# A change to a kernel

A Trainium2 kernel in raw Bass. Each change is traced through the code before it is run; then its result is given, and at the end why.

## The inputs

From the reference program:

~~~python
D_MODEL = 1024
BATCH = 1
SEQ = 2048
DEPTH = 1
EPS = 1e-6
HEAD_DIM = 64
GLA_HEADS = 4
GLA_DK = 48
GLA_DV = 96
GLA_WIDTH = GLA_HEADS * GLA_DV
GLA_GATE_RANK = 16
GLA_GATE_TEMP = 16.0
GLA_CHUNK = 64
LRU_WIDTH = 256
LRU_BLOCKS = 8
LRU_BLOCK = LRU_WIDTH // LRU_BLOCKS
LRU_C = 8.0
LRU_CONV = 4
SWA_HEADS = 6
SWA_WIDTH = SWA_HEADS * HEAD_DIM
DILATED_PATTERNS = ((128, 1), (512, 4), (2048, 16))
SWA_BLOCK = 128
ROPE_THETA = 500000.0
ROPE_DIM = HEAD_DIM // 4
MIX_WIDTH = GLA_WIDTH + LRU_WIDTH + SWA_WIDTH
FFN_DIM = 2816
FFN_CONV = 3
IN_SPLITS = (GLA_HEADS * GLA_DK, GLA_HEADS * GLA_DK, GLA_WIDTH, GLA_WIDTH, GLA_GATE_RANK,
             LRU_WIDTH, LRU_WIDTH, SWA_WIDTH, SWA_WIDTH, SWA_WIDTH)
IN_COLS = sum(IN_SPLITS)
kernel_name = 'hymba_style_gla_rglru_dilated_swa_trunk'
_drawn_inputs = setup_inputs
def setup_inputs(seed: int = 0) -> dict:
    key = jax.random.key(seed)
    ks = jax.random.split(key, 22)
    a0 = jax.random.uniform(ks[12], (DEPTH, LRU_WIDTH), jnp.float32, minval=0.9, maxval=0.999)
    a_base = a0 ** (1.0 / LRU_C)
    lru_lambda = jnp.log(a_base) - jnp.log1p(-a_base)
    return {
        'x': jax.random.normal(ks[0], (BATCH, SEQ, D_MODEL), jnp.float32),
        'norm_mix': _gain(ks[1], (DEPTH, D_MODEL)),
        'w_in': _normal(ks[2], (DEPTH, D_MODEL, IN_COLS), D_MODEL ** -0.5),
        'gla_w_gate': _normal(ks[3], (DEPTH, GLA_GATE_RANK, GLA_HEADS * GLA_DK), GLA_GATE_RANK ** -0.5),
        'gla_b_gate': _normal(ks[4], (DEPTH, GLA_HEADS * GLA_DK), 0.1),
        'gla_norm': _gain(ks[5], (DEPTH, GLA_DV)),
        'lru_conv_w': _normal(ks[6], (DEPTH, LRU_CONV, LRU_WIDTH), LRU_CONV ** -0.5),
        'lru_conv_b': _normal(ks[7], (DEPTH, LRU_WIDTH), 0.02),
        'lru_w_a': _normal(ks[8], (DEPTH, LRU_BLOCKS, LRU_BLOCK, LRU_BLOCK), LRU_BLOCK ** -0.5),
        'lru_b_a': _normal(ks[9], (DEPTH, LRU_WIDTH), 0.1),
        'lru_w_x': _normal(ks[10], (DEPTH, LRU_BLOCKS, LRU_BLOCK, LRU_BLOCK), LRU_BLOCK ** -0.5),
        'lru_b_x': _normal(ks[11], (DEPTH, LRU_WIDTH), 0.1),
        'lru_lambda': lru_lambda,
        'lru_norm': _gain(ks[13], (DEPTH, LRU_WIDTH)),
        'swa_norm': _gain(ks[14], (DEPTH, SWA_WIDTH)),
        'w_out': _normal(ks[15], (DEPTH, MIX_WIDTH, D_MODEL), MIX_WIDTH ** -0.5),
        'norm_ffn': _gain(ks[16], (DEPTH, D_MODEL)),
        'ffn_w_up': _normal(ks[17], (DEPTH, D_MODEL, 2 * FFN_DIM), D_MODEL ** -0.5),
        'ffn_conv_w': _normal(ks[18], (DEPTH, FFN_CONV, 2 * FFN_DIM), FFN_CONV ** -0.5),
        'ffn_conv_b': _normal(ks[19], (DEPTH, 2 * FFN_DIM), 0.02),
        'ffn_w_down': _normal(ks[20], (DEPTH, FFN_DIM, D_MODEL), FFN_DIM ** -0.5),
        'norm_final': _gain(ks[21], (D_MODEL,)),
    }
def setup_inputs(seed=0):
    import zlib
    import numpy as np
    out = dict(_drawn_inputs(seed))
    spreads = {}
    factors = {'gla_b_gate': 4.209, 'lru_b_a': 5.98, 'lru_b_x': 4.622, 'ffn_conv_b': 4.633}
    for name, (base, spread) in spreads.items():
        noise = np.random.default_rng([zlib.crc32(name.encode()), seed]).standard_normal(out[name].shape)
        drawn = base * np.exp(spread * noise) if base else spread * noise
        out[name] = __import__('jax').numpy.asarray(drawn.astype(out[name].dtype))
    for name, factor in factors.items():
        out[name] = (out[name] * factor).astype(out[name].dtype)
    return out
~~~

## The kernel

This version passes the check below. Parts that the changes do not touch are left out, as marked.

~~~python
from contextlib import ExitStack
import numpy as np
import concourse.bass as bass
from concourse import mybir
F32 = mybir.dt.float32
F32R = mybir.dt.float32r
BF16 = mybir.dt.bfloat16
ALU = mybir.AluOpType
ACT = mybir.ActivationFunctionType
AX = mybir.AxisListType
P = 128
D = 1024
KT = D // P
S = 2048
NB = 512
BLOCKS = S // NB
# ... lines 17 to 24 left out
CH = 128
# ... lines 26 to 35 left out
FIRST = 2 * BLOCKS
LR_AT = [12 + 7 * b for b in range(BLOCKS)]
GL_AT = [45 + 11 * c // 4 for c in range(CHUNKS)]
# ... lines 39 to 45 stand in the diff
    nc.clear_and_free_semaphores(used)
    nc.all_engine_barrier()
def product(pe, out, w_hi, w_lo, x_hi, x_lo, x_ready=None):
# ... lines 49 to 60 left out
def mixer_front(nc, x_t, norm_gain, w_tiles, rope, proj_t, gate_w, gate_b, chunk_starts, causal, ident, gla_gain, lr_consts, lr_gate_w, mix_t,
                stored, first_in, qk_first, idb, ident_bf, mask, masks):
    with ExitStack() as ctx:
        used = []
        ctx.callback(free_semaphores, nc, used)
        def sb(name, shape, dt=F32):
            return ctx.enter_context(nc.sbuf_tensor(name, shape, dt))
# ... lines 68 to 74 left out
        w_raw = sb("ip_w_raw", [P, KT, P])
        staged = sb("ip_staged", [P, 2, NB])
# ... lines 77 to 87 stand in the diff
        q_in = placed("gl_q_in", [P, 2, GP, CH], 0)
        k_in = placed("gl_k_in", [P, 2, GP, CH], 2048)
# ... lines 90 to 106 left out
        keep = placed("gl_keep", [P, 2, CH], 30208, mybir.dt.uint32)
# ... lines 108 to 140 left out
        square_ready = sem("ip_square_ready")
# ... lines 142 to 148 left out
        w_ready = sem("ip_w_ready")
# ... lines 150 to 238 left out
        def add_squares(engine, b, odd):
            for k in range(KT // 2):
                n = KT // 2 * b + k
                engine.wait_ge(square_ready, 2 * n + odd + 1)
# ... lines 243 to 252 left out
        def _(sp):
            for p in range(2):
                sp.sem_inc(stored[p], 16)
            def load_weights(t):
                if t > 0:
                    sp.wait_ge(w_ready, t)
                sp.dma_start(w_raw[:, :, :], w_tiles[t]).then_inc(w_loaded, 16)
            def load_x(b):
                if b >= 2:
                    sp.wait_ge(x_ready, KT * (b - 1))
                    sp.wait_ge(square_ready, KT * (b - 1))
# ... lines 264 to 347 left out
            sp.dma_start(gain[:, :], norm_gain).then_inc(gain_in, 16)
# ... lines 349 to 432 left out
        def _(act):
# ... lines 434 to 445 left out
            def square_x(b):
                for k in range(KT):
# ... lines 448 to 450 left out
                    act.activation(squares[:, n % 3, :], x_in[:, b % 2, k, :], ACT.Square).then_inc(square_ready, 1)
# ... lines 452 to 502 left out
            def lr_std(b):
                act.wait_ge(lr_sums_done, b + 1)
                act.wait_ge(lr_h_ready, LT * (b + 1))
                act.activation(lr_rstd[:, :], banks[6][:, :], ACT.Sqrt, bias=eps[:, :], scale=1.0 / LW).then_inc(lr_std_ready, 1)
# ... lines 507 to 554 left out
            def gl_std(j):
# ... lines 556 to 558 left out
                act.activation(gl_rstd[:, j % 4, :], ss[:, j % 4, :], ACT.Ln, bias=eps[:, :], scale=1.0 / DV).then_inc(ln_ready, 1)
# ... lines 560 to 610 left out
        def _(dve):
            dve.sem_inc(bank_free, 8)
            dve.memset(ones[:, :], 1.0).then_inc(consts_ready, 1)
            dve.memset(eps[:, :], EPS).then_inc(consts_ready, 1)
            def weights_low(t, p):
                dve.wait_ge(w_hi_ready, t + 1)
                dve.tensor_tensor(w_lo[:, p, :, :], w_raw[:, :, :], w_hi[:, p, :, :].bitcast(F32),
                                  ALU.subtract).then_inc(w_ready, 1)
# ... lines 619 to 841 left out
        def _(pe):
            pe.wait_ge(consts_ready, 2)
            def project(n):
                t, b = place(n)
                p = t % 2
                if n < FIRST:
                    if b == 0:
                        pe.wait_ge(w_ready, t + 1)
# ... lines 850 to 854 left out
                else:
                    if b == 0:
                        pe.wait_ge(w_ready, t + 1)
# ... lines 858 to 982 left out
GROUPS = HEADS // 2
# ... lines 984 to 1005 left out
def dilated_attention(nc, proj_t, ident, swa_gain, v_scratch, o_scratch, mix_t, w_down, s_t,
                      proj_stored, first_in, qk_first, idb, mask, w_slabs, w_loaded, w_first_loaded, mix_loaded, out_stored, w_raw, mix_in, w_first, mix_fifth, mix_even_hi):
    with ExitStack() as ctx:
        used = []
        ctx.callback(free_semaphores, nc, used)
        def sb(name, shape, dt=F32):
            return ctx.enter_context(nc.sbuf_tensor("at_" + name, shape, dt))
# ... lines 1013 to 1017 left out
        gain = sb("gain", [P, GROUPS])
        eps = sb("eps", [P, 1])
# ... lines 1020 to 1136 left out
        def _(sp):
# ... lines 1138 to 1181 left out
            def load_first_of_projection():
# ... lines 1183 to 1188 left out
                sp.dma_start(mix_fifth[:, :], mix_t[4, :, blk(0)]).then_inc(mix_loaded[4], 16)
# ... lines 1190 to 1197 left out
            sp.dma_start(gain[:, :], swa_gain).then_inc(gain_in, 16)
# ... lines 1199 to 1302 left out
        def _(act):
# ... lines 1304 to 1338 left out
            def norm(i):
# ... lines 1340 to 1347 left out
                act.activation(ss[:, i % 2, :], ss[:, i % 2, :], ACT.Ln, bias=eps[:, :], scale=1.0 / CW).then_inc(ln_ready, 1)
# ... lines 1349 to 1352 left out
            for j in range(TURNS + 5):
# ... lines 1354 to 1368 left out
                if j == TURNS:
                    act.wait_ge(w_first_loaded, 16)
                    act.activation(w_first[:, 0, :, :], w_raw[:, 0, :, 0:P], ACT.Copy).then_inc(first_hi_ready, 1)
# ... lines 1372 to 1376 left out
        def _(dve):
            dve.memset(eps[:, :], EPS).then_inc(cleared, 1)
# ... lines 1379 to 1419 left out
            def take_outputs(i):
# ... lines 1421 to 1427 left out
                dve.tensor_tensor(out[:, b % 2, :, r::4], v_bank[:, 0:CW].rearrange("p (g i) -> p g i", g=GROUPS),
                                  gain[:, :].unsqueeze(2).to_broadcast([P, GROUPS, SPAN]), ALU.mult).then_inc(out_ready, 1)
# ... lines 1430 to 1569 left out
def shape_constants():
# ... lines 1571 to 1577 left out
    for head in range(2):
        lo = slice(head * HD, head * HD + rot // 2)
        hi = slice(head * HD + rot // 2, head * HD + rot)
        rope[lo, 0] = rope[hi, 0] = np.cos(angle)
        rope[lo, 1], rope[hi, 1] = -np.sin(angle), np.sin(angle)
# ... lines 1583 to 1594 left out
OUT_SLABS = KT // 2
HALVES = 2
HALF = S // HALVES
HB = HALF // NB
TAPS = 3
OC = KT // 2
KP = PAIRS // 2
# ... lines 1602 to 1610 stand in the diff
    with ExitStack() as ctx:
        used = []
        ctx.callback(free_semaphores, nc, used)
        def sb(name, shape, dt=F32):
            return ctx.enter_context(nc.sbuf_tensor("op_" + name, shape, dt))
# ... lines 1616 to 1634 stand in the diff
        consts_ready = sem("consts_ready")
        second_hi_ready = sem("second_hi_ready")
        second_ready = sem("second_ready")
        w_hi_ready = sem("w_hi_ready")
        w_ready = sem("w_ready")
# ... lines 1640 to 1644 left out
        square_ready = sem("square_ready")
# ... lines 1646 to 1654 left out
        h_stored = [sem(f"h_stored{o}") for o in range(7)]
        block = ctx.enter_context(nc.Block())
        xs = [x_first[:, :, :], x_second[:, :, :], x_third[:, :, :], x_first[:, :, :]]
        def blk(b):
            return slice(b * NB, (b + 1) * NB)
        def mix_at(n):
            return mix_fifth[:, :] if n == 4 else mix_in[:, n % RING, :]
# ... lines 1662 to 1667 left out
        def _(sp):
            def load_weights(n):
                sp.wait_ge(w_ready, n - 1)
# ... lines 1671 to 1679 left out
            def load_x(b):
                if b == 3:
                    sp.wait_ge(h_stored[T1], 16)
                    sp.wait_ge(h_stored[T4], 16)
                if b == 2:
                    sp.wait_ge(product_done, 2)
                    sp.wait_ge(mix_ready, 5)
# ... lines 1687 to 1701 stand in the diff
                sp.wait_ge(done, count)
                sp.dma_start(h_t[o], at).then_inc(h_stored[o], 16)
# ... lines 1704 to 1708 left out
            sp.dma_start(gain[:, :], norm_gain).then_inc(gain_in, 16)
            load_mix(1)
            load_x(2)
            for b in range(BLOCKS):
                sp.wait_ge(added, KT * (b + 1))
                sp.dma_start(x2_t[:, :, blk(b)], xs[b]).then_inc(x2_stored, 16)
                if b == 0:
                    load_mix(2)
                if b == 1:
# ... lines 1718 to 1723 stand in the diff
                    store_h(T2, xs[1][:, KH:, :], t_ready, 3 * KH)
                    store_h(T4, xs[0][:, KH:, :], t_ready, 4 * KH)
# ... lines 1726 to 1729 left out
        def _(act):
# ... lines 1731 to 1744 left out
            def square(b):
                for k in range(KT):
                    n = KT * b + k
                    act.wait_ge(added, n + 1)
# ... lines 1749 to 1755 stand in the diff
                for i in range(KH):
                    act.activation(h_hi[:, i, :], h_raw[:, B00, i, :], ACT.Copy).then_inc(h_hi_ready, 1)
                act.wait_ge(slab_in[0], 16)
                act.activation(slot[:, 0, :], slab[:, 0, 0, :], ACT.Copy).then_inc(h_hi_ready, 1)
            def root(b):
                act.wait_ge(sum_done, b + 1)
                act.activation(rstd[:, blk(b)], sum_bank[:, :], ACT.Ln, bias=eps[:, :], scale=1.0 / D).then_inc(std_ready, 1)
# ... lines 1763 to 1772 left out
            for n in range(2, OUT_SLABS):
# ... lines 1774 to 1782 left out
                square(b)
        @block.gpsimd
# ... lines 1785 to 1790 stand in the diff
                pool.tensor_tensor(slab[:, 0, 2, :], slab[:, 0, 0, :], slab[:, 0, 2, :], ALU.subtract)
# ... lines 1792 to 1798 stand in the diff
                        pool.wait_ge(summed, n)
                        ins = pool.tensor_tensor(total[:, b % 2, :], total[:, b % 2, :], squares[:, n % 2, :], ALU.add)
                    else:
# ... lines 1802 to 1806 left out
        def _(dve):
            dve.memset(ones[:, :], 1.0).then_inc(consts_ready, 1)
            dve.memset(eps[:, :], EPS).then_inc(consts_ready, 1)
# ... lines 1810 to 1813 left out
            def weights_low(n):
                dve.wait_ge(w_hi_ready, n + 1)
                at = slice(n * 2 * P, (n + 1) * 2 * P if n else P)
                dve.tensor_tensor(w_lo[:, :, at], w_raw[:, n % 2, :, :] if n else w_raw[:, 0, :, 0:P], w_hi[:, :, at].bitcast(F32),
                                  ALU.subtract).then_inc(w_ready, 1)
# ... lines 1819 to 1831 left out
            for n in range(2, OUT_SLABS):
                weights_low(n)
            def norm(b, k):
                if b == 0 and k == 0:
                    dve.wait_ge(gain_in, 16)
                if k == 0:
                    dve.wait_ge(rstd_ready, b + 1)
                    dve.wait_ge(x2_stored, 16 * (b + 1))
                dve.scalar_tensor_tensor(out=xs[b][:, k, :], in0=xs[b][:, k, :], scalar=gain[:, k:k + 1], in1=rstd[:, blk(b)],
                                         op0=ALU.mult, op1=ALU.mult).then_inc(normed, 1)
            def combine(o, k):
                first, second = xs[0], xs[1]
                if o == T1:
                    if k == 0:
                        dve.wait_ge(normed, 2 * KT)
                        dve.wait_ge(h_stored[B00], 16)
                    ins = dve.tensor_tensor(first[:, k, :], second[:, k, :], first[:, k, :], ALU.subtract)
                elif o == T3:
                    dve.wait_ge(t_ready, k + 1)
                    ins = dve.tensor_tensor(second[:, k, :], second[:, KH + k, :], second[:, k, :], ALU.subtract)
                elif o == T2:
                    if k == 0:
                        dve.wait_ge(h_stored[B11], 16)
                    dve.wait_ge(t_ready, KH + k + 1)
                    ins = dve.tensor_tensor(second[:, KH + k, :], second[:, KH + k, :], first[:, k, :], ALU.subtract)
                else:
                    if k == 0:
                        dve.wait_ge(h_stored[B10], 16)
# ... lines 1860 to 1862 left out
            def low_first_of_ffn():
                for i in range(KH):
                    dve.wait_ge(h_hi_ready, i + 1)
                    dve.tensor_tensor(h_lo[:, B00, i, :], h_raw[:, B00, i, :], h_hi[:, i, :].bitcast(F32), ALU.subtract)
                dve.wait_ge(h_hi_ready, KH + 1)
                dve.tensor_tensor(slot[:, 1, :], slab[:, 0, 0, :], slot[:, 0, :].bitcast(F32), ALU.subtract)
            for b in range(BLOCKS):
                dve.wait_ge(x_loaded[b % 2], 16 * (b // 2 + 1))
                for m in range(KT):
                    n = KT * b + m
                    if b + 1 < BLOCKS:
                        low(b + 1, m)
# ... lines 1875 to 1881 stand in the diff
                            norm(b - 1, k)
                    if b == 2 and m in (4, 5, 6, 7):
                        for k in range(KH):
                            combine((T1, T3, T2, T4)[m - 4], k)
        @block.tensor
        def _(pe):
            pe.wait_ge(consts_ready, 2)
            def sum_squares(b):
# ... lines 1890 to 1892 left out
                pe.matmul(sum_bank[:, :], ones[:, :], total[:, b % 2, :], start=True, stop=True).then_inc(sum_done, 1)
            for ks in (range(5), range(5, KT)):
                for m in range(2):
                    if m and ks[0] == 0:
                        pe.wait_ge(second_ready, 1)
                    for k in ks:
                        if m == 0:
                            pe.wait_ge(mix_ready, k + 1)
                        hi, lo = (w_hi[:, k, P:2 * P], w_lo[:, k, P:2 * P]) if m else (w_first[:, 0, k, :], w_first[:, 1, k, :])
                        ins = three_passes(pe, banks[m][:, :], hi, lo, mix_hi[0][:, k, :], mix_lo[0][:, k, :], k == 0, k == ks[-1],
# ... lines 1903 to 1905 left out
            for b in range(BLOCKS):
                if b:
                    pe.wait_ge(mix_ready, KT * (b + 1))
                for m in range(KT):
# ... lines 1910 to 1914 left out
                    if b == 0 and m % 2 == 0:
                        pe.wait_ge(w_ready, m // 2 + 1)
                    if n == KT:
                        pe.wait_ge(w_ready, 1)
# ... lines 1919 to 1925 left out
def conv_ffn(nc, x2_t, h_t, slabs, w_down, conv, gains, rstd, a_t, s_t, t_t, out_t, origin, x2_stored, h_in, slab_in,
             b_raw, b_lo, b_hi_first, raw, s12, ring_first, op_squares, op_total):
    with ExitStack() as ctx:
        used = []
        ctx.callback(free_semaphores, nc, used)
        def sb(name, shape, dt=F32):
            return ctx.enter_context(nc.sbuf_tensor("ff_" + name, shape, dt))
        def sem(name):
            used.append(nc.alloc_semaphore("ff_" + name))
            return used[-1]
# ... lines 1936 to 1942 stand in the diff
            return nc.alloc_sbuf_tensor_at("ff_" + name, shape, dt, offset=origin + offset)
        at_e = 6 * TILE
        at_u = at_e + 3 * 2048
# ... lines 1946 to 1952 stand in the diff
        y_gate = placed("y_gate", [P, HALF], at_y)
        y_val = placed("y_val", [P, HALF], at_y + 4096)
        t_sum = placed("t_sum", [P, 3, NB], at_t)
        raw_ring = [placed(f"raw_ring{j}", [P, 2, KH * P], AT_RING + (RING - 1 - j) * SLOT) for j in range(RING)]
        x_of = [placed("x_first", [P, KT, NB], at_t + 3 * 2048 - KT * 2048), placed("x_second", [P, KT, NB], at_e)]
        squares = placed("squares", [P, 2, NB], at_e + KT * 2048)
        spare = placed("spare", [P, 2, 2, KH * P], 5 * TILE)
        e_down = placed("e_down", [P, OC, NB], AT_RAW + 8192)
        conv_all = sb("conv_all", [P, PAIRS, 2, TAPS + 1])
        halo = sb("halo", [P, PAIRS, 2, TAPS - 1])
        gain = sb("gain", [P, 2, KT])
        ones = sb("ones", [P, P])
        eps = sb("eps", [P, 1])
        banks = [ctx.enter_context(nc.psum_tensor(f"ff_bank{i}", [P, NB], F32)) for i in range(8)]
        out_rstd = rstd[:, 0:HALF]
        total = rstd[:, HALF:S]
# ... lines 1969 to 2006 left out
        square_ready = sem("square_ready")
# ... lines 2008 to 2016 left out
        DOWN = [("A11", "B11", 0, True), ("A12", "B21", 0, False), ("S2", "T2", 1, True), ("S1", "T1", 0, True),
                ("S3", "T3", 1, False), ("S4", "B22", 0, False), ("A22", "T4", 1, False)]
# ... lines 2019 to 2032 left out
        INDEX = {use: m for m, use in enumerate(ORDER)}
        LEAD = 9
# ... lines 2035 to 2061 left out
        def in_half(half, b):
            return slice(half * HALF + b * NB, half * HALF + (b + 1) * NB)
# ... lines 2064 to 2069 left out
        NORM = [(B00, B00, 0, 0), (T3, "B01", 0, 1), (B11, B11, 1, 1), (B10, B10, 1, 0)]
        NORM_AT = {B00: 0, "B01": 1, B11: 2, B10: 3}
        T_AT = {T1: 0, T2: 1, T4: 2, T3: 3}
        HI = [B00, T1, T2, B10, T3, T4, B11]
        HI_AT = {o: i for i, o in enumerate(HI)}
        @block.sync
        def _(sp):
# ... lines 2077 to 2089 left out
            def store_a(half, g):
                sp.wait_ge(gated, PAIRS * half + g + 1)
                sp.dma_start(a_t[g, :, half * HALF:(half + 1) * HALF], y_val[:, :]).then_inc(a_stored, 16)
# ... lines 2093 to 2143 left out
            sp.dma_start(gain[:, :, :], gains).then_inc(gain_in, 16)
            sp.wait_ge(x2_stored, 16 * BLOCKS)
# ... lines 2146 to 2173 left out
        def _(pool):
            def combine_b(o):
                for k in range(KH):
# ... lines 2177 to 2179 left out
                    elif o == T2:
                        pool.wait_ge(normed, 8 + k + 1)
                        pool.wait_ge(t_ready, 4 * T_AT[T1] + k + 1)
                        ins = pool.tensor_tensor(b_raw[:, T2, k, :], b_raw[:, B11, k, :], b_raw[:, T1, k, :], ALU.subtract)
                    elif o == T4:
                        pool.wait_ge(normed, 12 + k + 1)
                        pool.wait_ge(t_ready, 4 * T_AT[T2] + k + 1)
# ... lines 2187 to 2207 left out
            def save_halo(g, a):
                pool.wait_ge(moved, 4 * g + (2 if a else 4))
                pool.tensor_copy(halo[:, g, a, :], u[:, a, HALF:HALF + TAPS - 1]).then_inc(halo_saved, 1)
            def set_halo(g, a):
# ... lines 2212 to 2215 left out
                pool.tensor_copy(u[:, a, 0:TAPS - 1], halo[:, g, a, :]).then_inc(halo_set, 1)
# ... lines 2217 to 2242 left out
            def totals(half, ts):
                for t in ts:
                    n = 4 * OC * half + t
                    b = final(t)[1]
                    pool.wait_ge(square_ready, n + 1)
# ... lines 2248 to 2257 left out
            pool.memset(u[:, :, 0:TAPS - 1], 0.0).then_inc(halo_zeroed, 1)
            for half in range(HALVES):
# ... lines 2260 to 2283 left out
                if half == 0:
                    for o in (T1, T2, T4, T3):
# ... lines 2286 to 2295 left out
        def _(act):
            def high_b(half, i):
                o, k = HI[i // KH], i % KH
                if half == 0:
                    act.wait_ge(h_in[o], 16)
                elif o in NORM_AT:
                    if o == B11:
# ... lines 2303 to 2306 left out
                act.activation(b_hi[o][:, k, :], b_raw[:, o, k, :], ACT.Copy).then_inc(b_hi_ready, 1)
            def high_w(half, m):
                name, g = ORDER[m]
                G = PAIRS * half + g
                if name[0] == "S":
                    act.wait_ge(s_ready, 4 * G + int(name[1]))
                else:
                    act.wait_ge(slab_in[g % 2], 16 * (PAIRS // 2 * half + g // 2 + 1))
                if m >= RING:
                    act.wait_ge(product_done, USES * half + m - RING + 1)
                elif half:
                    j = slot(half, m)
                    if j < 3:
                        act.wait_ge(d_lo_ready, 2 * STEPS)
                    else:
                        act.wait_ge(down_done, OC * (STEPS - 4 + ((j - 3) // 2 - STEPS) % 4 + 1))
                act.activation(ring[slot(half, m)][:, 0, :], source(half, m), ACT.Copy).then_inc(w_hi_ready, 1)
            def keep(half, g, i):
                G = PAIRS * half + g
                act.wait_ge(product_done, use_at(half, ("A00", "S2", "S3")[i], g) + 1)
                if G:
                    act.wait_ge(moved, 4 * (G - 1) + (1, 4, 2)[i])
                if half and g == 0:
                    act.wait_ge(out_stored[1], 32)
                act.activation(e[:, i, :], banks[X[g % 2]][:, :], ACT.Copy).then_inc(e_ready[i], 1)
            def tap(half, g, a):
# ... lines 2333 to 2336 left out
                if G == 0 and a == 0:
                    act.wait_ge(x2_stored, 16 * BLOCKS)
# ... lines 2339 to 2352 left out
                act.activation((y_gate if a else y_val)[:, :], u[:, a, TAPS - 1:], ACT.Identity, bias=conv_all[:, g, a, TAPS:TAPS + 1],
                               scale=conv_all[:, g, a, TAPS - 1:TAPS]).then_inc(gate_tapped if a else val_tapped, 1)
# ... lines 2355 to 2357 left out
            def high_step(half, n):
# ... lines 2359 to 2364 left out
                for i, to in enumerate((act_slot(half, n), weight_slot(half, n))):
# ... lines 2366 to 2371 left out
            def square(half, t):
# ... lines 2373 to 2379 left out
                act.activation(squares[:, t % 2, :], x_of[b][:, o, :], ACT.Square).then_inc(square_ready, 1)
            def root_of_projection():
                at = rstd[:, (BLOCKS - 1) * NB:]
                act.wait_ge(op_sum_done, 1)
                act.activation(at, banks[3][:, :], ACT.Ln, bias=eps[:, :], scale=1.0 / D).then_inc(op_std_ready, 1)
                act.wait_ge(op_std_ready, 1)
                act.activation(at, at, ACT.Exp, scale=-0.5).then_inc(op_rstd_ready, 1)
            def root(half, b):
# ... lines 2388 to 2392 left out
                act.activation(out_rstd[:, blk(b)], banks[SUM[b]][:, :], ACT.Ln, bias=eps[:, :], scale=1.0 / D).then_inc(std_ready, 1)
                act.wait_ge(std_ready, n)
                act.activation(out_rstd[:, blk(b)], out_rstd[:, blk(b)], ACT.Exp, scale=-0.5).then_inc(rstd_ready, 1)
            for half in range(HALVES):
                if half == 0:
                    act.sem_inc(b_hi_ready, KH)
# ... lines 2399 to 2411 stand in the diff
                    ahead = [LEAD + 7 * g + i for i in range(7)] if g + 1 < PAIRS else []
                    ahead = [m for m in ahead if m < USES]
                    def high_next(i):
                        if i < len(ahead):
                            high_w(half, ahead[i])
                    high_next(0)
                    if g:
                        tap(half, g - 1, 0)
                        keep(half, g, 1)
                    high_next(1)
# ... lines 2422 to 2428 stand in the diff
                    high_next(4)
                    if g + 1 == PAIRS:
# ... lines 2431 to 2453 left out
                if half == 0:
                    for m in range(8):
                        high_w(1, m)
                    square(0, 3 * OC)
                    square(0, 3 * OC + 1)
                    keep(1, 0, 0)
                    square(0, 3 * OC + 2)
                    square(0, 3 * OC + 3)
                    high_w(1, 8)
                    keep(1, 0, 1)
# ... lines 2464 to 2469 left out
        def _(dve):
            dve.memset(ones[:, :], 1.0).then_inc(consts_ready, 1)
            dve.memset(eps[:, :], EPS).then_inc(consts_ready, 1)
            def norm_b(i):
# ... lines 2474 to 2480 left out
                dve.scalar_tensor_tensor(out=at, in0=at, scalar=gain[:, 0, kappa * KH + k:kappa * KH + k + 1], in1=rstd[:, in_half(1, b)],
                                         op0=ALU.mult, op1=ALU.mult).then_inc(normed, 1)
            def low_b(half, i):
                o, k = HI[i // KH], i % KH
                dve.wait_ge(b_hi_ready, 28 * half + 4 * HI_AT[o] + k + 1)
                if half:
                    reader = {B00: T1, T1: T2, T2: T4, B10: T4, T3: T3, T4: T4, B11: T3}[o]
                    dve.wait_ge(t_ready, 4 * T_AT[reader] + k + 1)
                dve.tensor_tensor(b_lo[:, o, k, :], b_raw[:, o, k, :], b_hi[o][:, k, :].bitcast(F32), ALU.subtract).then_inc(b_lo_ready, 1)
            def low_w(half, m):
                M = USES * half + m
                dve.wait_ge(w_hi_ready, M + 1)
                at = slot(half, m)
                dve.tensor_tensor(ring[at][:, 1, :], source(half, m), ring[at][:, 0, :].bitcast(F32),
                                  ALU.subtract).then_inc(w_lo_ready, 1)
            def move(half, g, q):
# ... lines 2497 to 2506 left out
                out = u[:, a, TAPS - 1 + b * NB:TAPS - 1 + (b + 1) * NB]
# ... lines 2508 to 2516 left out
            def convolve(half, g, a):
# ... lines 2518 to 2525 left out
                for s, t in enumerate((1, 0)):
# ... lines 2527 to 2529 left out
                    dve.scalar_tensor_tensor(out=at, in0=u[:, a, t:t + HALF], scalar=conv_all[:, g, a, t:t + 1], in1=at,
# ... lines 2531 to 2536 left out
            def low_step(half, n):
                N = STEPS * half + n
                for i, to in enumerate((act_slot(half, n), weight_slot(half, n))):
# ... lines 2540 to 2554 left out
            def scale_out(half, b, tiles):
                dve.wait_ge(rstd_ready, HB * half + (1 if b else 2))
                for o in tiles:
                    at = x_of[b][:, o, :]
                    dve.scalar_tensor_tensor(out=at, in0=at, scalar=gain[:, 1, o:o + 1], in1=out_rstd[:, blk(b)],
                                             op0=ALU.mult, op1=ALU.mult).then_inc(out_ready, 1)
            for half in range(HALVES):
                if half == 0:
                    dve.sem_inc(b_lo_ready, KH)
# ... lines 2564 to 2573 stand in the diff
                    def low_next(i):
                        if i < len(ahead):
                            low_w(half, ahead[i])
# ... lines 2577 to 2610 left out
                if half == 0:
                    for m in range(8):
                        low_w(1, m)
                drain(half, 5)
                if half == 0:
                    low_w(1, 8)
                scale_out(half, 0, range(KT))
        @block.tensor
        def _(pe):
            pe.wait_ge(consts_ready, 2)
            def multiply(half, m):
# ... lines 2622 to 2624 left out
                o, bank, first = {"A00": (B00, X, True), "S1": (T1, Y, True), "S2": (T2, X, False), "A01": (B10, Z, True),
                                  "S3": (T3, X, False), "A11": (T4, X, False), "S4": (B11, Y, False)}[name]
# ... lines 2627 to 2644 left out
                for k in range(KH):
# ... lines 2646 to 2648 left out
                    ins = three_passes(pe, out, ring[at][:, 0, cols], ring[at][:, 1, cols], b_hi[o][:, k, :], b_lo[:, o, k, :],
# ... lines 2650 to 2670 left out
            def sum_squares(half, b):
                pe.wait_ge(drained, OC * GROUPS_OF_DRAINS * half + OC * (5 - b) + SUM[b] % OC + 1)
                pe.wait_ge(totalled, 4 * OC * half + OC * (4 - b))
                pe.matmul(banks[SUM[b]][:, :], ones[:, :], total[:, blk(b)], start=True, stop=True).then_inc(sum_done, 1)
            for half in range(HALVES):
                for m in range(USES):
                    multiply(half, m)
                    if half == 0 and m == 0:
                        pe.matmul(banks[3][:, :], ones[:, :], op_total[:, 1, :], start=True, stop=False)
                        pe.matmul(banks[3][:, :], ones[:, :], op_squares[:, 1, :], start=False, stop=True).then_inc(op_sum_done, 1)
# ... lines 2681 to 2689 left out
            pe.matmul(bank, ones[:, :], total[:, blk(0)], start=True, stop=False)
            for i in range(OC):
                pe.wait_ge(square_ready, 7 * OC + i + 1)
                pe.matmul(bank, ones[:, :], squares[:, i % 2, :], start=False, stop=i == OC - 1).then_inc(tail_summed, 1)
def mixer_constants():
    starts = np.ones((P, CH), np.float32)
# ... lines 2696 to 2699 left out
def program(nc, t, out_t):
# ... lines 2701 to 2712 left out
    ffn_places = [ffn_placed("b_raw", [P, 7, KH, NB], AT_B_LO), ffn_placed("b_lo", [P, 7, KH, NB], AT_B_LO, F32R),
                  ffn_placed("b_hi_first", [P, KH, NB], AT_B_HI, F32R), ffn_placed("raw", [P, 2, 4, KH * P], AT_RAW),
                  ffn_placed("s12", [P, 2, KH * P], AT_S),
                  ffn_placed("ring0", [P, 2, KH * P], AT_RING + (RING_SLOTS - 1) * 2 * KH * P * 4, F32R),
                  ffn_placed("op_squares", [P, 2, NB], OP_SQUARES), ffn_placed("op_total", [P, 2, NB], OP_TOTAL)]
# ... lines 2718 to 2723 left out
    idb = nc.alloc_sbuf_tensor_at("at_idb", [P, P], BF16, offset=ATTENTION_CONSTS)
    mask = nc.alloc_sbuf_tensor_at("at_mask", [P, 3, 2 * SPAN], BF16, offset=ATTENTION_CONSTS + 256)
# ... lines 2726 to 2729 left out
    h_in = [sem(f"ff_h_in{o}") for o in range(7)]
    slab_in = [sem(f"ff_slab_in{i}") for i in range(2)]
    x2_stored = sem("op_x2_stored")
# ... lines 2733 to 2739 stand in the diff
        mixer_front(nc, t["x_t"], t["norm_mix"], t["w_in"], t["rope"], proj_t, t["gla_w_gate"], t["gla_b_gate"], t["starts"], t["causal"], t["ident"],
                    t["gla_norm"], t["lru"], t["lru_w"], mix_t,
# ... lines 2742 to 2745 left out
    with ExitStack() as ctx:
        ctx.callback(free_semaphores, nc, across)
        rstd = ctx.enter_context(nc.sbuf_tensor("ffn_rstd", [P, S], F32))
        output_projection(nc, mix_t, t["x_t"], t["w_out"], t["gains"][:, 0, :], rstd, x2_t, h_t, FFN_ORIGIN, w_loaded, mix_loaded, out_stored,
                          *op_places, x2_stored, h_in, slab_in, t["slabs"], *ffn_places)
        conv_ffn(nc, x2_t, h_t, t["slabs"], t["w_down"], t["conv"], t["gains"], rstd, a_t, s_t, t_t, out_t, FFN_ORIGIN, x2_stored, h_in, slab_in, *ffn_places)
# ... lines 2752 to 2756 left out
def kernel(**inputs):
# ... lines 2758 to 2777 left out
    for s, name in enumerate(("lru_w_a", "lru_w_x")):
# ... lines 2779 to 2783 left out
    w_out_slabs = a["w_out"][0].reshape(KT, P, OUT_SLABS, 2 * P).transpose(2, 1, 0, 3)
# ... lines 2785 to 2789 left out
    arrays["conv"] = flat(conv.reshape(TAPS + 1, 2, PAIRS, P).transpose(3, 2, 1, 0))
# ... lines 2791 to 2799 left out
~~~

## The check

Each version is built for the chip and then run in the instruction-level simulator with its race detector on. The run must end, and the outputs must be finite and agree with the reference within bounds. A version can fail by a data race, a semaphore race, a deadlock, NaN or inf, wrong values, a read of memory that it has not written, or a refusal by the build. The simulator fills memory that was never written with NaN and refuses most reads of bytes that still belong to an earlier tile. The race detector takes semaphore waits and drains, with what follows from them, as order. Queue order serves between TensorE's matmuls and transposes, except in the row-tile case below; on another engine it does not order a compute instruction's write after an earlier compute instruction's read, whatever the distance. It also counts as data races, when nothing orders them, two engines on one PSUM bank and 32-partition quadrant, reads included; two matmuls from different row tiles of one tiling mode into one bank and quadrant; and two Pool instructions in which different Q7 cores both read or both write the same 16 partitions, the cores being counted from each operand's start partition. A wait on an engine's compute instruction covers its earlier compute instructions. Most reads of SBUF or PSUM bytes last written under another tensor's name are refused, padding included.

## Change 1, to the kernel above

~~~diff
--- before.py
+++ after.py
@@ -39,7 +39,7 @@
 GL_TURN_AT = [max(GL_AT[c] + 4, 54 + c) for c in range(CHUNKS)]
 FRONT_ORIGIN = 165888
 QK_FIRST = FRONT_ORIGIN + 45088
-ATTENTION_CONSTS = FRONT_ORIGIN + 60672
+ATTENTION_CONSTS = FRONT_ORIGIN + 61056
 HD = 64
 ROTATE = [i ^ 8 if i < 16 else i for i in range(32)]
 def free_semaphores(nc, used):
@@ -77,11 +77,11 @@
         rstd = sb("ip_rstd", [P, S])
         MAP = 62464
         sb("front_map", [P, MAP // 4])
-        gain = sb("ip_gain", [P, KT])
-        ones = sb("ip_ones", [P, P])
-        eps = sb("ip_eps", [P, 1])
         def placed(name, shape, offset, dt=F32):
             return nc.alloc_sbuf_tensor_at(name, shape, dt, offset=FRONT_ORIGIN + offset)
+        gain = placed("ip_gain", [P, KT], 59584)
+        ones = placed("ip_ones", [P, P], 59648)
+        eps = placed("ip_eps", [P, 1], 60160)
         x_in = placed("ip_x_in", [P, 2, KT, NB], 0)
         squares = placed("ip_squares", [P, 3, NB], 32768)
         total = placed("ip_total", [P, 2, 2, NB], 38912)
@@ -1602,9 +1602,9 @@
 KH = KT // 2
 FFN_ORIGIN = 9344
 RING_SLOTS = 11
-AT_RING, AT_S, AT_B_HI, AT_RAW, AT_B_LO = 86048, 131104, 135200, 143392, 159776
-OP_SQUARES, OP_TOTAL, OP_MIX_EVEN, OP_W_RAW, OP_MIX_IN = 84000, 88096, 159776, 192544, 208928
-B00, T1, T2, B10, T3, T4, B11 = range(7)
+AT_RING, AT_S, AT_B_HI, AT_RAW, AT_B_LO = 86528, 131584, 135680, 201216, 143872
+OP_SQUARES, OP_TOTAL, OP_MIX_EVEN, OP_W_RAW, OP_MIX_IN = 84480, 88576, 160256, 201216, 193024
+T3, T4, B00, T1, T2, B10, B11 = range(7)
 def output_projection(nc, mix_t, x_t, w_slabs, norm_gain, rstd, x2_t, h_t, origin, w_loaded, mix_loaded, out_stored,
                       w_raw, mix_in, w_first, mix_fifth, mix_even,
                       x2_stored, h_in, slab_in, slabs, h_raw, h_lo, h_hi, slab, slab_sums, slot, squares, total):
@@ -1616,19 +1616,19 @@
         def sem(name):
             used.append(nc.alloc_semaphore("op_" + name))
             return used[-1]
-        sb("map", [P, 217120 // 4])
+        sb("map", [P, 217600 // 4])
         def placed(name, shape, offset, dt=F32):
             return nc.alloc_sbuf_tensor_at("op_" + name, shape, dt, offset=origin + offset)
         RING = 4
         w_hi = placed("w_hi", [P, KT, D], 0, F32R)
         w_lo = placed("w_lo", [P, KT, D], 32768, F32R)
-        x_first = placed("x_first", [P, KT, NB], 67616)
-        mix_odd = [placed(f"mix_odd_{name}", [P, KT, NB], 92192 + 16384 * i, F32R) for i, name in enumerate(("hi", "lo"))]
-        ones = placed("ones", [P, P], 124960)
-        eps = placed("eps", [P, 1], 125472)
-        gain = placed("gain", [P, KT], 125504)
-        x_second = placed("x_second", [P, KT, NB], 127008)
-        x_third = placed("x_third", [P, KT, NB], 143392)
+        x_first = placed("x_first", [P, KT, NB], 68096)
+        mix_odd = [placed(f"mix_odd_{name}", [P, KT, NB], 92672 + 16384 * i, F32R) for i, name in enumerate(("hi", "lo"))]
+        ones = placed("ones", [P, P], 65536)
+        eps = placed("eps", [P, 1], 66048)
+        gain = placed("gain", [P, KT], 66080)
+        x_second = placed("x_second", [P, KT, NB], 127488)
+        x_third = placed("x_third", [P, KT, NB], 143872)
         mix_hi, mix_lo = (mix_even[0], mix_odd[0]), (mix_even[1], mix_odd[1])
         banks = [ctx.enter_context(nc.psum_tensor(f"op_bank{i}", [P, NB], F32)) for i in range(4)]
         sum_bank = ctx.enter_context(nc.psum_tensor("op_sum_bank", [P, NB], F32))
@@ -1687,15 +1687,17 @@
                 sp.dma_start(xs[b], x_t[:, :, blk(b)]).then_inc(x_loaded[b % 2], 16)
             def load_first_of_ffn():
                 sp.wait_ge(product_done, KT * 3)
+                for o in range(7):
+                    sp.wait_ge(h_stored[o], 16)
                 for o in (B00, T1, T2, B10, T3, T4, B11):
-                    sp.wait_ge(h_stored[o], 16)
                     if o == T3:
-                        sp.wait_ge(w_ready, OUT_SLABS)
+                        sp.wait_ge(x2_stored, 16 * 3)
+                        sp.wait_ge(square_ready, KT * 3)
                     if o == B11:
                         sp.wait_ge(mix_ready, KT * BLOCKS)
                     sp.dma_start(h_raw[:, o, :, :], h_t[o]).then_inc(h_in[o], 16)
-                sp.wait_ge(x2_stored, 16 * 3)
-                sp.wait_ge(square_ready, KT * 3)
+            def load_first_slabs():
+                sp.wait_ge(w_ready, OUT_SLABS)
                 for g in range(2):
                     sp.dma_start(slab[:, g, :, :], slabs[g]).then_inc(slab_in[g], 16)
             def store_h(o, at, done, count):
@@ -1718,6 +1720,7 @@
                     store_h(B00, xs[0][:, 0:KH, :], normed, KH)
                     store_h(B10, xs[0][:, KH:, :], normed, KT)
                     load_mix(3)
+                    load_first_slabs()
                     store_h(B11, xs[1][:, KH:, :], normed, 2 * KT)
                     store_h(T1, xs[0][:, 0:KH, :], t_ready, KH)
                     store_h(T3, xs[1][:, 0:KH, :], t_ready, 2 * KH)
@@ -1749,7 +1752,7 @@
                     if n >= 2:
                         act.wait_ge(summed, n - 1)
                     act.activation(squares[:, n % 2, :], xs[b][:, k, :], ACT.Square).then_inc(square_ready, 1)
-                    if b == BLOCKS - 1 and k == 4:
+                    if b == BLOCKS - 1 and k == 3:
                         high_first_of_ffn()
             def high_first_of_ffn():
                 act.wait_ge(h_in[B00], 16)
@@ -1785,6 +1788,7 @@
         def _(pool):
             def sums_of_first_slab():
                 pool.wait_ge(slab_in[0], 16)
+                pool.wait_ge(h_in[B00], 16)
                 pool.tensor_tensor(slab_sums[:, 0, :], slab[:, 0, 2, :], slab[:, 0, 3, :], ALU.add).then_inc(slab_summed, 1)
                 pool.wait_ge(slab_summed, 1)
                 pool.tensor_tensor(slab_sums[:, 1, :], slab_sums[:, 0, :], slab[:, 0, 0, :], ALU.subtract)
@@ -1792,7 +1796,7 @@
             for b in range(BLOCKS):
                 for k in range(KT if b + 1 < BLOCKS else KT - 1):
                     n = KT * b + k
-                    if n == KT * BLOCKS - 3:
+                    if n == KT * BLOCKS - 4:
                         sums_of_first_slab()
                     pool.wait_ge(square_ready, n + 1)
                     if k:
@@ -1875,7 +1879,7 @@
                     dve.wait_ge(product_done, n + 1)
                     at = xs[b][:, m, :]
                     dve.tensor_tensor(at, banks[n % 4][:, :], at, ALU.add).then_inc(added, 1)
-                    if b == BLOCKS - 1 and m == 5:
+                    if b == BLOCKS - 1 and m == 4:
                         low_first_of_ffn()
                     if b in (1, 2) and m in (3, 4):
                         for k in range(KH * (m - 3), KH * (m - 2)):
@@ -1936,7 +1940,7 @@
         RING = RING_SLOTS
         SLOT = 2 * KH * P * 4
         TILE = KH * NB * 4
-        U_BYTES = 2 * (TAPS - 1 + HALF) * 4 + 16
+        U_BYTES = 2 * (TAPS - 1 + HALF) * 4 + 496
         MAP = 14 * TILE + RING * SLOT + 2 * 8192 + 4096 + 3 * 2048 + U_BYTES + 8192 + 8192 + 3 * 2048
         sb("map", [P, MAP // 4])
         def placed(name, shape, offset, dt=F32):
@@ -1946,7 +1950,7 @@
         at_y = at_u + U_BYTES
         at_sums = at_y + 8192
         at_t = at_sums + 8192
-        b_hi = [b_hi_first] + [placed(f"b_hi{o}", [P, KH, NB], (o - 1) * TILE, F32R) for o in range(1, 7)]
+        b_hi = [b_hi_first if o == B00 else placed(f"b_hi{o}", [P, KH, NB], (o if o < B00 else o - 1) * TILE, F32R) for o in range(7)]
         ring = [ring_first] + [placed(f"ring{j}", [P, 2, KH * P], AT_RING + (RING - 1 - j) * SLOT, F32R) for j in range(1, RING)]
         e = placed("e", [P, 3, NB], at_e)
         u = placed("u", [P, 2, TAPS - 1 + HALF], at_u)
@@ -2399,13 +2403,14 @@
                     act.sem_inc(w_hi_ready, 1)
                     for i in range(1, 7):
                         high_w(0, i)
+                        if i == 6:
+                            high_w(0, 7)
                         for k in range(KH):
                             high_b(0, KH * i + k)
+                        if i in (1, 3, 5):
+                            keep(0, 0, i // 2)
                     act.wait_ge(consts_ready, 2)
                     act.wait_ge(consts_in, 16)
-                    keep(0, 0, 0)
-                    keep(0, 0, 1)
-                    high_w(0, 7)
                     high_w(0, 8)
                     root_of_projection()
                 for g in range(PAIRS):
@@ -2422,7 +2427,8 @@
                     high_next(2)
                     if g + 1 == PAIRS:
                         high_step(half, 0)
-                    keep(half, g, 2)
+                    if half or g:
+                        keep(half, g, 2)
                     high_next(3)
                     if g + 1 < PAIRS:
                         keep(half, g + 1, 0)
@@ -2564,10 +2570,11 @@
                     dve.sem_inc(w_lo_ready, 1)
                     for o in range(1, 7):
                         low_w(0, o)
+                        if o == 6:
+                            low_w(0, 7)
                         for i in range(4 * o, 4 * o + 4):
                             low_b(0, i)
-                    for m in range(7, LEAD):
-                        low_w(0, m)
+                    low_w(0, 8)
                 for g in range(PAIRS):
                     ahead = [LEAD + 7 * g + i for i in range(7)] if g + 1 < PAIRS else []
                     ahead = [m for m in ahead if m < USES]
@@ -2733,7 +2740,7 @@
     def placed(name, shape, offset, dt=F32):
         return nc.alloc_sbuf_tensor_at("op_" + name, shape, dt, offset=FFN_ORIGIN + offset)
     op_places = [placed("w_raw", [P, 2, KT, 2 * P], OP_W_RAW), placed("mix_in", [P, 4, NB], OP_MIX_IN),
-                 placed("w_first", [P, 2, KT, P], 143392, F32R), placed("mix_fifth", [P, NB], 151584),
+                 placed("w_first", [P, 2, KT, P], 143872, F32R), placed("mix_fifth", [P, NB], 152064),
                  [placed(f"mix_even_{name}", [P, KT, NB], OP_MIX_EVEN + 16384 * i, F32R) for i, name in enumerate(("hi", "lo"))]]
     with ExitStack() as ctx:
         ctx.enter_context(nc.sbuf_tensor("pad_to_1k", [P, 224], F32))
~~~

### Trace

1. Diff in order.
 - ATTENTION_CONSTS moves up 384 bytes (`idb`, `mask`).
 - Front `gain`, `ones`, `eps` move from the stack into the map at 59584, 59648, 60160.
 - The AT_* and OP_* offsets change, and six of the seven tile names get new numbers.
 - The projection map becomes 217600. `x_*` and `mix_odd` shift by 480, and `ones`, `eps`, `gain` go to 65536.
 - `load_first_of_ffn` waits all `h_stored` first; slabs split into `load_first_slabs`, called in b == 1.
 - `high_first_of_ffn` moves to k == 3, the Pool sums to n == 28 with an `h_in[B00]` wait, and `low_first_of_ffn` to m == 4.
 - U_BYTES gets +480, and `b_hi` placement follows the numbering.
 - FFN prologue: `high_w(0, 7)`, `low_w(0, 7)` and three `keep` calls move. `w_first` and `mix_fifth` shift.

2. Front constants. `mask` is 3 * 2 * SPAN bf16. With SPAN = 128 (its line is left out) it takes 1536 bytes, so the constants span 226944 to 228736. The old ones ended at 228352, the map's end, where the stacked `gain` then began. Those stack tensors are gone, so bytes 228352 to 228736 carry only the mask. The partition ends at 229376. The new `ones` spans 59648 to 60160 and `eps` 60160 to 60164, clear of 61056 and of each other. The extent of the buffer at QK_FIRST (45088) is left out, so its end against 59584 stays unseen.

3. Projection layout, relative to 9344. `w_hi` 0 to 32768, `w_lo` to 65536, `ones` 65536 to 66048, `eps` 66048, `gain` 66080 to 66112, `x_first` 68096 to 84480, `squares` to 88576, `total` to 92672, `mix_odd` to 125440, `x_second` 127488 to 143872, `x_third` to 160256, `mix_even` to 193024, `mix_in` to 201216, `w_raw` to 217600. No unintended overlap; `w_first` (143872 to 152064) and `mix_fifth` (to 154112) lie under `x_third`, and `load_x(2)` waits `product_done` 2 and `mix_ready` 5.

4. FFN tiles under the new numbers: T3 143872, T4 152064, B00 160256, T1 168448, T2 176640, B10 184832, B11 193024, end 201216. Slabs take 201216 to 217600. So T3 and T4 lie on `x_third`, B00 to B10 exactly on `mix_even`, B11 on `mix_in`, and slabs on `w_raw`.
 - B00, T1, T2, B10 need block 2's products finished: `product_done, KT * 3` = 24 covers them. Block 3 uses `mix_odd`.
 - T3 and T4 need `x_third` free: its readers are the x2 store (48) and ACT squares (24), both waited at o == T3, before T4 too. Norms touch only blocks 0 and 1.
 - B11 needs `mix_ready` 32, kept.
 - Slabs need `w_raw` consumed: `w_ready, OUT_SLABS` is 4, reached after `weights_low(3)`, whose earlier work on DVE is covered; ACT's reads precede through `w_hi_ready`.

5. Does the early slab load hang SP? DVE issues `weights_low(2)` and `(3)` before its block loop, so reaching 4 needs nothing from SP's later stores. It closes.

6. Could all seven `h_stored` waits block? The stores are issued in SP's b == 1 branch; the last, T4, needs `t_ready` 16 from DVE at b = 2, m = 7. Block 2's x was loaded before the loop. Nothing there needs block 3's x. It closes.

7. `h_hi` is 135680 to 143872, `slot` 127488 to 131584, `slab_sums` 131584 to 135680: all on `x_second`. The slab load no longer implies those bytes are free. ACT waits `h_in[B00]` first, and that DMA was issued after all seven stores, including B11, T3 and T2 out of `x_second`; T4's store implies the last combine. Pool writes `slab_sums` after its added `pool.wait_ge(h_in[B00], 16)`. DVE writes `slot[:, 1]` after `h_hi_ready` 5, thus after ACT's wait. ACT's old square reads of `x_second` precede `rstd`, the norms and the stores. With the added Pool wait, it holds.

8. Block 3 by hand. ACT squares n = 27 (needs `added` 28, `summed` 26), then the high part. Pool handles n = 27, stops at 28 for the sums, whose inputs need no ACT work. ACT n = 28 needs `summed` 27, already given. DVE adds n = 28, then waits `h_hi_ready` 1 to 5, which ACT raises after n = 27, needing of DVE's adds only `added` 28. No cycle. Pool's in-place write to `slab[:, 0, 2]` follows the `slab_summed` wait on its earlier reader.

9. FFN layout. U_BYTES = 8208 + 496 = 8704; `at_e` 49152, `at_u` 55296, `at_y` 64000, `at_sums` 72192, `at_t` 80384, +6144 = 86528 = AT_RING. Ring ends 131584, AT_S 135680, AT_B_HI 143872. MAP: 217120 + 480 = 217600. Absolute end 226944; `conv_all` 704, `halo` 352, `gain` 64, `ones` 512, `eps` at most 32 reach 228608, under 229376. `e_down` ends at 217600. `x_first` 70144 to 86528 clears `squares`, which ends at 69632.

10. `b_hi`: T3 0, T4 8192, T1 16384, T2 24576, B10 32768, B11 40960, end 49152 = `at_e`. `spare` at 5 * TILE still shares with B11's tile, as before. Semaphore thresholds use `HI_AT`, which keeps execution order. Whether an unprinted line slices tiles by number cannot be seen.

11. Op leftovers: `op_squares[:, 1]` is 86528 to 88576 and `op_total[:, 1]` 90624 to 92672, in ring slots 10 and 9. If slots follow use number, as the 11-slot ring suggests, m up to 8 stays clear, and m = 9 comes after `root_of_projection` waits `op_sum_done`.

12. Prologue. A00, S1, S2, A01, S3 stand at m = 0 to 4, matching the HI order. `keep` 0 at i = 1 needs product 0, prepared earlier. `keep` 1 at i = 3 needs product 2, whose high parts came at i = 2; DVE runs independently. `keep` 2 at i = 5 needs product 4, high parts at i = 4. With G = 0 there is no `moved` wait, and the Copy here is given no bias. The loop's `keep(half, g, 2)` is skipped exactly once. `high_w` 7 and `low_w` 7 keep the count order: low waits 8, ACT gives 8 before tile 6's high parts.
 One question: product 3 or 4 could need `banks[3]`, drained only by the later `root_of_projection`. The bank lists and the waits in `multiply` are left out; no printed line shows such use.

13. Prefetch addresses during attention: `w_raw` 210560 to 226944 ends exactly at the constants, `mix_in` 202368 to 210560. QK_FIRST is 210976, so the first weight slab now covers bytes of it that it formerly did not. The waits of that load are in left-out lines; no printed line shows a fault.

14. Weighing: the printed lines give no failure. Riskiest new access is the Pool write of `slab_sums` over `x_second`, closed by the `h_in[B00]` wait behind seven `h_stored` waits. Residual doubt is the prefetch of step 13 (race) and the bank question of step 12 (hang). The forecast is a pass.

Verdict before the run: it passes the check (chance of passing: 71 in 100).

### Result

The version passed the check. It also gave the right result on a Trainium2 chip.

## Why change 1 passed

A near version failed with a data race:

~~~text
RaceCondition: Single-core race (core 0)
WRITE(op_mix_in_61) without proper synchronization with prior op READ(at_idb_58) which is PE instruction #4283, but this WRITE is only synchronized with PE instructions through #4257. The current op is SDMA packets on HWDGE queue of SP (qSPDynamicHW) engines 0,1,2,3,4,5,6,7,8,9,10,11,12,13,14,15 (#406 on engine 0).
Prior Instruction I-11391 :  PE Matmult out=[dt.float32@at_s0_set+512:[[1024, 128], [1, 256]]] in=[dt.bfloat16@at_mask_59_set+256:[[768, 128], [1, 256]], dt.bfloat16@at_idb_58_set:[[128, 128], [1, 128]]] start_tensor_calc=True stop_tensor_calc=False tile_size=(128, 128) tile_position=(0, 0) 
[cut]
~~~

From that version to this one (the hunks that bear on the fault; 11 others are left out):

~~~diff
--- before.py
+++ after.py
@@ -40,5 +40,5 @@
 FRONT_ORIGIN = 165888
 QK_FIRST = FRONT_ORIGIN + 45088
-ATTENTION_CONSTS = FRONT_ORIGIN + 60672
+ATTENTION_CONSTS = FRONT_ORIGIN + 61056
 HD = 64
 ROTATE = [i ^ 8 if i < 16 else i for i in range(32)]
@@ -78,9 +78,9 @@
         MAP = 62464
         sb("front_map", [P, MAP // 4])
-        gain = sb("ip_gain", [P, KT])
-        ones = sb("ip_ones", [P, P])
-        eps = sb("ip_eps", [P, 1])
         def placed(name, shape, offset, dt=F32):
             return nc.alloc_sbuf_tensor_at(name, shape, dt, offset=FRONT_ORIGIN + offset)
+        gain = placed("ip_gain", [P, KT], 59584)
+        ones = placed("ip_ones", [P, P], 59648)
+        eps = placed("ip_eps", [P, 1], 60160)
         x_in = placed("ip_x_in", [P, 2, KT, NB], 0)
         squares = placed("ip_squares", [P, 3, NB], 32768)
@@ -1603,7 +1603,7 @@
 FFN_ORIGIN = 9344
 RING_SLOTS = 11
-AT_RING, AT_S, AT_B_HI, AT_RAW, AT_B_LO = 86528, 131584, 135680, 143872, 160256
-OP_SQUARES, OP_TOTAL, OP_MIX_EVEN, OP_W_RAW, OP_MIX_IN = 84480, 88576, 160256, 193024, 209408
-B00, T1, T2, B10, T3, T4, B11 = range(7)
+AT_RING, AT_S, AT_B_HI, AT_RAW, AT_B_LO = 86528, 131584, 135680, 201216, 143872
+OP_SQUARES, OP_TOTAL, OP_MIX_EVEN, OP_W_RAW, OP_MIX_IN = 84480, 88576, 160256, 201216, 193024
+T3, T4, B00, T1, T2, B10, B11 = range(7)
 def output_projection(nc, mix_t, x_t, w_slabs, norm_gain, rstd, x2_t, h_t, origin, w_loaded, mix_loaded, out_stored,
                       w_raw, mix_in, w_first, mix_fifth, mix_even,
~~~

The tightest place is the end of the projection map. `w_raw` now takes relative 201216 to 217600, so it ends at 9344 + 217600 = 226944. `idb` starts at 165888 + 61056 = 226944. They touch without sharing a byte, because `ATTENTION_CONSTS = FRONT_ORIGIN + 61056`.

The near version had already shifted its map by 480 bytes but kept the constants at + 60672, which is 226560. Its `mix_in` at 209408 ran from 218752 to 226944. The last of its four slots, from 224896, therefore covered all of `idb` (226560 to 226816) and the first 128 bytes of `mask`. The message names that pair: an SP DMA write of `op_mix_in_61` against PE #4283 reading `at_idb_58`, ordered only through #4257. No wait protected `idb`, since the layout had meant the two to be disjoint. In the passing kernel before the change `mix_in` ended at 226464, below 226560.

Moving `mix_in` alone would not do: `w_raw` now ends at the same 226944. The raised constants push `mask` to 228736, past 228352 where the stacked front `gain` began, so `gain`, `ones` and `eps` had to leave that place; this version puts them inside the map. The deciding rule comes from the message: a write over bytes with an unordered earlier reader is a race.

The trace in hindsight. Steps 2, 3, 9 and 13 decide it. Step 13 reached the critical boundary, "ends exactly at the constants", but step 14 ranked the Pool write of `slab_sums` as riskiest; the near run's fault lay at that boundary.



Step 2 took SPAN as 128 from a left-out line; the message's 768-element stride of `at_mask_59` fits it. Step 11 guessed the slot numbering, step 12 lacked the bank lists and the waits in `multiply`, and step 13 lacked the prefetch waits. The pass settles for the checker the prefetch race, the `banks[3]` hang, tile slicing by number in step 10, and the front buffer's end in step 2. The chip run gave the right result.

To carry over. When a map of fixed SBUF offsets is shifted or reordered, recompute the absolute end of its last buffers and compare it with tensors placed from another origin that an earlier phase still reads while prefetches land. If those tensors move, check what stood above them too.
